# A change to a kernel

A Trainium2 kernel in Tile. Each change is traced through the code before it is run; then its result is given, and at the end why.

## The inputs

From the reference program:

~~~python
D_MODEL = 1024
BATCH = 1
SEQ = 512
DEPTH = 1
N_HEADS_RWKV = 8
HEAD_RWKV = 64
RWKV_WIDTH = N_HEADS_RWKV * HEAD_RWKV
LORA_W = 64
LORA_A = 64
LORA_G = 128
RWKV_GN_EPS = 64e-5
N_HEADS_NSA = 8
N_KV_GROUPS = 2
HEADS_PER_GROUP = N_HEADS_NSA // N_KV_GROUPS
HEAD_NSA = 64
NSA_Q_WIDTH = N_HEADS_NSA * HEAD_NSA
NSA_KV_WIDTH = N_KV_GROUPS * HEAD_NSA
CMP_BLOCK = 32
CMP_STRIDE = 16
CMP_HIDDEN = 128
SEL_BLOCK = 64
N_SELECT = 16
WINDOW = 512
Q_BLOCK = 128
N_BAND = WINDOW // Q_BLOCK + 1
NEG_INF = -1e30
FORCED_SCORE = 1e4
NUM_BUCKETS = 32
MAX_DISTANCE = 1024
N_GROUPS = 4
EXPERTS_PER_GROUP = 8
N_EXPERTS = N_GROUPS * EXPERTS_PER_GROUP
TOP_K_INNER = 2
D_EXPERT = 512
MOE_BLOCK = 128
ALPHA = (2 * DEPTH) ** 0.25
BETA = (8 * DEPTH) ** -0.25
LN_EPS = 1e-5
SHIFT_SPLITS = (RWKV_WIDTH, RWKV_WIDTH, RWKV_WIDTH, LORA_W, LORA_A, LORA_G)
SHIFT_WIDTH = 3 * RWKV_WIDTH + LORA_W + LORA_A + LORA_G
kernel_name = 'hybrid_rwkv7_nsa_hmoe_deepnorm'
~~~

The reference program's inputs, by name, type and shape:

~~~text
x: float32 [1, 512, 1024]
rel_bias: float32 [32, 8]
w_in: float32 [1, 1024, 5144]
shift_mu: float32 [1, 1792]
rw_w0: float32 [1, 512]
rw_w2: float32 [1, 64, 512]
rw_a0: float32 [1, 512]
rw_a2: float32 [1, 64, 512]
rw_g2: float32 [1, 128, 512]
rw_kk: float32 [1, 512]
rw_ka: float32 [1, 512]
rw_rk: float32 [1, 8, 64]
rw_ln_g: float32 [1, 512]
rw_ln_b: float32 [1, 512]
cmp_pe_k: float32 [1, 32, 64]
cmp_w1_k: float32 [1, 2048, 128]
cmp_w2_k: float32 [1, 128, 64]
cmp_pe_v: float32 [1, 32, 64]
cmp_w1_v: float32 [1, 2048, 128]
cmp_w2_v: float32 [1, 128, 64]
w_up_rwkv: float32 [1, 512, 1024]
w_up_nsa: float32 [1, 512, 1024]
w_out: float32 [1, 1024, 1024]
ln1_g: float32 [1, 1024]
ln1_b: float32 [1, 1024]
router_group_w: float32 [1, 1024, 4]
router_group_b: float32 [1, 4]
router_expert_w: float32 [1, 1024, 32]
router_expert_b: float32 [1, 32]
exp_w1: float32 [1, 32, 1024, 512]
exp_w3: float32 [1, 32, 1024, 512]
exp_w2: float32 [1, 32, 512, 1024]
ln2_g: float32 [1, 1024]
ln2_b: float32 [1, 1024]
~~~

## The kernel

This version passes the check below. Parts that the changes do not touch are left out, as marked.

~~~python
import math
from contextlib import ExitStack, nullcontext
import numpy as np
import concourse.bass as bass
import concourse.tile as tile
from concourse import mybir
from concourse._compat import with_exitstack
F32 = mybir.dt.float32
F32R = mybir.dt.float32r
BF16 = mybir.dt.bfloat16
I32 = mybir.dt.int32
AF = mybir.ActivationFunctionType
ALU = mybir.AluOpType
AX = mybir.AxisListType
PSUM = bass.MemoryType.PSUM
DRAM = bass.MemoryType.DRAM
S = 512
D = 1024
NT = S // 128
KD = D // 128
CH = 64
NCH = S // CH
DECAY_C = math.exp(-0.5)
NEG = -1e30
ALPHA = 2.0 ** 0.25
LN_EPS = 1e-5
GN_EPS = 64e-5
T2, T4, T2N = 9, 7, 7
LAT = 2.5
QLAT = 9.0
HOP = 0.8
NZ = 5
LAG = 1.3
NWARM, EARLY, WOFF, FINE = 2, 7, 2, 9
PAIRS, PQ, LF0, LASTF, SC = 11, 2, 2, 1, 2
LASTC, HALFAT = 256, 6
T5_STARTS = [16, 21, 27, 35, 46, 59, 77, 99, 128, 166, 216, 280, 363, 470, 609]
def _const_layout():
    lay, off = {}, 0
    for n, w in (("ident", 128), ("iota64", 64), ("rev32", 32), ("slot", 4), ("tok", 4), ("ones64", 128), ("ones2", 2), ("ma", 64),
                 ("mr", 64), ("lvl", 2 * 64), ("m16", 64), ("eye16", 256), ("rowm", 4), ("t5", 640), ("tri", 128)):
        lay[n] = (off, w)
        off += w
    return lay, off
CL, CW = _const_layout()
CM, CF = CL["ones64"][0], CL["t5"][0]
def _consts():
    c = np.zeros((128, CW), np.float32)
    def put(n, a):
        o, w = CL[n]
        c[:a.shape[0], o:o + w] = a
# ... lines 52 to 80 left out
    def __init__(self, nc, outs):
        self.nc, self.outs = nc, outs or {}
    def __call__(self, name, dst_fn, src):
        if name in self.outs:
            self.nc.sync.dma_start(dst_fn(self.outs[name]), src)
class PEQueue:
    def __init__(self, nc):
        self.e, self.us = nc.tensor, 0.0
    def matmul(self, out, lhsT, rhs, **kw):
        n = 1
        for s in rhs.shape[1:]:
            n *= s
        self.us += max(n, 256) / 2400 if rhs.dtype == F32R else max(4 * n, 128) / 2400
        return self.e.matmul(out, lhsT, rhs, **kw)
    def transpose(self, out, in_, idn):
        self.us += 0.11
        return self.e.transpose(out, in_, idn)
def run_streams(gens, pe):
    END = object()
# ... lines 100 to 103 left out
    while gens:
        c = [g for g in gens if g not in stuck and ready[g] <= clock]
        if not c:
            c = [g for g in gens if g not in stuck]
            assert c, "streams wait for each other"
            clock = min(ready[g] for g in c)
# ... lines 110 to 123 left out
def trunk_kernel(ctx, tc, I, cst, out, dbg_outs=None, stop=None):
# ... lines 125 to 129 left out
    constm = ctx.enter_context(tc.tile_pool(name="constm", bufs=1))
    csm = constm.tile([128, CM], F32, name="csm")
    nc.scalar.dma_start(csm[:, 0:128], cst[:, 0:128])
    keep = ctx.enter_context(tc.tile_pool(name="keep", bufs=1))
    frs = ctx.enter_context(ExitStack())
    wp = ctx.enter_context(tc.tile_pool(name="wp", bufs=1))
    ws = wp.tile([128, 4, 1024], F32, name="ws", tag="wu")
    wps = ctx.enter_context(ExitStack())
    wq = wps.enter_context(tc.tile_pool(name="wq", bufs=1))
    mix = ctx.enter_context(ExitStack())
    const = mix.enter_context(tc.tile_pool(name="const", bufs=1))
    csf = const.tile([128, CF - CM], F32, name="csf")
    def C(n):
        o, w = CL[n]
        return csm[:, o:o + w] if o < CM else csf[:, o - CM:o - CM + w]
    ident = C("ident")
    epsln = constm.tile([128, 2], F32, name="epsln")
    nc.gpsimd.memset(epsln[:, 0:1], LN_EPS)
    nc.gpsimd.memset(epsln[:, 1:2], GN_EPS)
    scr = ctx.enter_context(tc.tile_pool(name="dram", bufs=1, space=DRAM))
    yT = keep.tile([128, 2, 4, S], F32, name="yT", tag="k0")
    yrT, ynT = yT[:, 0], yT[:, 1]
    pst = ctx.enter_context(ExitStack())
    ps = pst.enter_context(tc.tile_pool(name="ps", bufs=1, space=PSUM))
    def bank(tag="w"):
        return ps.tile([128, 512], F32, name="ps_" + tag, tag=tag, bufs={"w": 3, "a": 2}.get(tag, 1))
    def bank_a():
        return bank("a")
    rw = mix.enter_context(tc.tile_pool(name="rw", bufs=1))
    nst = ctx.enter_context(ExitStack())
    ns = nst.enter_context(tc.tile_pool(name="ns", bufs=1))
    xh = keep.tile([128, KD, S], F32R, name="xh", tag="k1")
    xl = keep.tile([128, KD, S], F32R, name="xl", tag="k2")
    xin = []
    for t in range(NT):
        xt = rw.tile([128, D], F32, name="xin", tag="t4", bufs=T4)
        nc.sync.dma_start(xt, x2[t * 128:(t + 1) * 128])
        xin.append(xt)
    prow = const.tile([42, 128], F32, name="prow")
    PR = {}
# ... lines 170 to 178 left out
    prm = const.tile([128, 42], F32, name="prm")
    omm = const.tile([128, 14], F32, name="omm")
    def pr(n, j):
        return prm[:, PR[n] + j:PR[n] + j + 1]
    loads = []
    def load_split(pieces, raw3=None, eng=None, hi_eng=nc.scalar.copy):
        raw = wq.tile([128, 1024], F32, name="wraw", tag="wraw", bufs=2)
        loads.append(0)
        n = (len(loads) + WOFF) % 3
        hi, lo = (ws[:, 2 * n + m].bitcast(F32R) if n < 2 else wq.tile([128, 1024], F32R, name="w%d" % m, tag="w%d" % m) for m in range(2))
        for dst, src in pieces:
            nc.sync.dma_start(dst(raw), src)
        w = raw3 or 1024
        hi_eng(hi[:, :w], raw[:, :w])
        (eng or nc.gpsimd).tensor_sub(lo[:, :w], raw[:, :w], hi[:, :w].bitcast(F32))
        return hi, lo
    def kview(t, w):
        return t[:, :KD * w].rearrange("p (k c) -> p k c", k=KD)
    def zload(c0, w=128, **engs):
        return load_split([(lambda t: kview(t, w), w_in[:, c0:c0 + w].rearrange("(k p) c -> p k c", p=128))], KD * w, **engs)
    warm = rw.tile([128, 1], F32, name="warm")
# ... lines 200 to 205 left out
    for k in range(KD):
        if not k:
            first.append(zload(1536, eng=nc.vector, hi_eng=nc.vector.tensor_copy))
        nc.scalar.copy(xh[:, k, :], xps[k])
# ... lines 210 to 213 left out
    lora = const.tile([128, 512], F32, name="lora")
    nc.sync.dma_start(lora[0:64], I["rw_w2"][0])
    nc.sync.dma_start(lora[64:128], I["rw_a2"][0])
    g2 = const.tile([128, 512], F32, name="g2")
    nc.sync.dma_start(g2, I["rw_g2"][0])
    def parameters():
        p = bank()
        pe.transpose(p[:, 0:42], prow, ident[:42, :42])
        nc.scalar.copy(prm, p[:, 0:42])
        nc.gpsimd.tensor_scalar(omm, prm[:, 0:14], -1.0, 1.0, op0=ALU.mult, op1=ALU.add)
    def mm3(p, ah, al, bh, bl, kd=KD, apart=False):
        n = 0
        pairs = (ah, bh), (al, bh), (ah, bl)
        steps = [[(k, q)] for q in pairs for k in range(kd)] if apart else [[(k, q) for q in pairs] for k in range(kd)]
        for step in steps:
            for k, (a, b) in step:
                pe.matmul(p, a(k), b(k), start=n == 0, stop=n == 3 * kd - 1)
                n += 1
            yield 0.0
    def drain(g):
        for _ in g:
            pass
    done = set()
    zt = {}
    def zblock(key, guard, c0, post, w=128, load=None, late=None):
        def run(wt):
            hi, lo = kview(wt[0], w), kview(wt[1], w)
            p = bank()
            yield from mm3(p[:w], lambda k: hi[:, k, :], lambda k: lo[:, k, :], lambda k: xh[:, k, :], lambda k: xl[:, k, :],
                           apart=key == ("wa",))
            if late:
                yield from need(late)
            if key == ("wa",):
                parameters()
            post(p)
        return key, guard, load or (lambda: zload(c0, w)), run
    def shifted(p, blk, z):
        nc.scalar.activation(z, p, AF.Copy, scale=omm[:, blk:blk + 1])
        nc.vector.scalar_tensor_tensor(z[:, 1:], p[:, :S - 1], prm[:, blk:blk + 1], z[:, 1:],
                                       op0=ALU.mult, op1=ALU.add)
        return z
# ... lines 255 to 267 left out
    def need(*keys):
        while not set(keys) <= done:
            yield None
    def T2t(name):
        return rw.tile([128, S], F32, name=name, tag="t2", bufs=T2)
    def T4t(name, *shape):
        return rw.tile([128] + list(shape), F32, name=name, tag="t4", bufs=T4)
    def c3(t):
        return t.rearrange("p (c t) -> p c t", t=CH)
    def c4(t):
        return t.rearrange("p (m e t) -> p m e t", e=2, t=CH)
    def parts(c):
        b = 64 * (c % 2)
        return slice(b, b + 64), slice(64 - b, 128 - b)
    HS = (slice(0, 64), slice(64, 128))
    zwa = rw.tile([128, S], F32, name="zwa")
    sgl = rw.tile([128, S], F32, name="sgl")
    sts = [rw.tile([128, 128], F32, name="st%d" % i) for i in range(2)]
    for t in sts:
        nc.gpsimd.memset(t, 0.0)
    vpad = rw.tile([128, CH + S], F32, name="vpad")
    nc.gpsimd.memset(vpad[:, 0:CH], 0.0)
    PC = rw.tile([128, 2, NCH], F32, name="PC")
    one = rw.tile([128, CH], F32, name="one")
    nc.gpsimd.memset(one, 1.0)
    def post_wa(p):
        shifted(p, 12, zwa)
        nc.scalar.activation(zwa[0:64], zwa[0:64], AF.Tanh)
    def post_g(p):
        shifted(p, 13, sgl)
        nc.scalar.activation(sgl, sgl, AF.Sigmoid)
    def post_rkv(n, blk):
        def f(p):
            zt[n] = shifted(p, blk, vpad[:, CH:] if n == "v" else rw.tile([128, S], F32, name="z" + n, tag="z" + n, bufs=1))
        return f
# ... lines 303 to 311 left out
    def rwkv_a(j, R):
# ... lines 313 to 329 left out
        P = rw.tile([128, NCH, CH + 1], F32, name="P", tag="P", bufs=1)
# ... lines 331 to 339 left out
        rn = rw.tile([128, 8], F32, name="rn", tag="rn", bufs=1)
# ... lines 341 to 353 left out
        AR = T4t("AR", 4, 4, CH)
# ... lines 355 to 360 left out
        k2 = T2t("k2")
        nc.vector.tensor_scalar(k2, a, -1.0, pr("ka", j), op0=ALU.add, op1=ALU.mult)
        nc.vector.scalar_tensor_tensor(k2, k2, 1.0, k, op0=ALU.add, op1=ALU.mult)
        bb = T2t("bb")
        nc.gpsimd.tensor_mul(bb, kkn, a)
        BK = T4t("BK", 4, 4, CH)
# ... lines 367 to 374 left out
        QA = rw.tile([128, 2, NCH, CH], F32, name="QA", tag="QA", bufs=1)
        QR = T4t("QR", 2, NCH, CH)
# ... lines 377 to 392 left out
        d16 = rw.tile([128, 8, 16], F32, name="d16", tag="d16", bufs=1)
        nc.vector.tensor_reduce(d16, dg.rearrange("p q (k c) -> p q c k", c=16), axis=AX.X, op=ALU.add)
        s1 = scr.tile([8, 128, 16], F32, name="s1", tag="s1", bufs=2)
        nc.sync.dma_start(s1.rearrange("q p c -> p q c"), d16)
        Dm = rw.tile([64, 16, 16], F32, name="Dm", tag="d1k", bufs=1)
        nc.sync.dma_start(Dm.rearrange("p r c -> p (r c)"), s1.rearrange("q (a r) c -> (q a) (r c)", r=16))
        X = rw.tile([64, 2, 16, 16], F32, name="X16", tag="X16", bufs=1)
        nc.gpsimd.tensor_copy(X[:, 0], C("eye16")[0:64].rearrange("p (r c) -> p r c", c=16))
        tm = rw.tile([64, 16, 16], F32, name="tm16", tag="tm16", bufs=1)
# ... lines 402 to 411 left out
        BN = BKc
# ... lines 413 to 423 left out
        s2 = scr.tile([2, 64, 256], F32, name="s2", tag="s2", bufs=2)
        nc.sync.dma_start(s2.rearrange("w p x -> p w x"), X.rearrange("p w r c -> p w (r c)"))
        X2c = rw.tile([128, 16, 16], F32, name="x2c", tag="d1k", bufs=1)
        nc.sync.dma_start(X2c, s2.rearrange("w (q a) (r c) -> (a r) (w q) c", a=8, c=16))
        T = T2t("T").rearrange("p (q t) -> p q t", t=CH)
        TT = T2t("TT").rearrange("p (q t) -> p q t", t=CH)
# ... lines 430 to 437 left out
        UV = T4t("UV", NCH, 128)
        LV = T2t("LV").rearrange("p (m h t) -> p m h t", h=2, t=CH)
# ... lines 440 to 461 left out
        def lm(i):
            return C("lvl")[:, None, 64 * i:64 * i + 64].to_broadcast([128, 8, CH])
        def b8(p):
            return p.rearrange("p (q t) -> p q t", t=CH)
        Z = T2t("Z").rearrange("p (q t) -> p q t", t=CH)
# ... lines 467 to 487 left out
    def rwkv_b(j, R):
# ... lines 489 to 492 left out
        for c in range(NCH):
# ... lines 494 to 496 left out
            if c:
                pe.matmul(rp[:, 0:128], ARc[:, c, :], st, start=True, stop=True)
                rh = rw.tile([128, 2, CH], F32, name="rh", tag="rh", bufs=2)
# ... lines 500 to 509 left out
            if c < NCH - 1:
# ... lines 511 to 521 left out
                if c < NCH - 2:
                    sP = rw.tile([128, 128], F32, name="sP", tag="sP", bufs=2)
# ... lines 524 to 530 left out
        mu = rw.tile([128, 8], F32, name="gnm", tag="gnm", bufs=2)
# ... lines 532 to 537 left out
        va = rw.tile([128, 8], F32, name="gnv", tag="gnm", bufs=2)
# ... lines 539 to 558 left out
    rrow_d = scr.tile([8, 640], F32, name="rrow_d")
    rrep_d = [scr.tile([128, 2, 640], F32, name="rrep%d" % j) for j in range(4)]
    def t2n(name, *shape):
        return ns.tile([128] + list(shape), F32, name=name, tag="t2n", bufs=T2N)
    def repeat(j):
        nc.sync.dma_start(rrep_d[j], rrow_d[j::4][None].to_broadcast([128, 2, 640]))
    def strip(j):
        t = ns.tile([128, 2, S], F32, name="strip", tag="strip", bufs=2)
        r = rrep_d[j]
        nc.sync.dma_start(t, bass.AP(tensor=r.tensor, offset=r.offset + 127, ap=[[1279, 128], [640, 2], [1, S]]))
        return t
    def split2(p, name, dup, scale=1.0, W=S):
        lo = ns.tile([128, W], F32R, name=name + "l", tag=name + "l", bufs=1)
        st = [ns.tile([128, W], F32R, name=name + "h%d" % g, tag=name + "h%d" % g, bufs=1) for g in range(2)]
        for g in range(2):
            nc.scalar.activation(st[g][HS[g]], p[HS[g]], AF.Copy, scale=scale)
            nc.vector.scalar_tensor_tensor(lo[HS[g]], p[HS[g]], scale, st[g][HS[g]].bitcast(F32),
                                           op0=ALU.mult, op1=ALU.subtract)
        for g in range(2):
            nc.gpsimd.dma_start(st[g][HS[1 - g]], st[g][HS[g]] if dup else lo[HS[g]])
        return st, lo
    def post_copy(key, tag, rows, w, func=AF.Copy):
        def f(p):
            zt[key] = ns.tile([128, w], F32, name="zn", tag=tag, bufs=1)
            nc.scalar.activation(zt[key][:rows], p[:rows], func)
        return f
    def post_zc(n, tag):
        def f(p):
            zt["zc" + n] = ns.tile([128, 2, 256], F32, name="zc", tag=tag, bufs=1)
            nc.scalar.copy(zt["zc" + n], p.rearrange("p (i e) -> p e i", e=2))
        return f
    def post_k(n):
        def f(p):
            zt["k%d" % n] = split2(p, "k%d" % n, True)
        return f
    def post_q(p):
        zt["q"] = split2(p, "q", False, scale=0.125)[0]
# ... lines 596 to 599 left out
        def qload(j=j):
            return load_split([(lambda t, g=g: kview(t, 128)[:, :, HS[g]],
                                w_in[:, 1792 + 256 * g + 64 * j:1792 + 256 * g + 64 * j + 64].rearrange("(k p) c -> p k c", p=128))
                               for g in range(2)])
# ... lines 604 to 608 left out
    def nsa():
        t5 = ns.tile([33, 640], F32, name="t5c", tag="strip", bufs=2)
        rb = ns.tile([33, 8], F32, name="rb")
# ... lines 612 to 614 left out
        rrow = ns.tile([8, 640], F32, name="rrow", tag="strip", bufs=2)
# ... lines 616 to 622 left out
        for n in "kv":
# ... lines 624 to 633 left out
            pe0 = ns.tile([16, 128], F32, name="pe0", tag="pe0", bufs=1)
            nc.gpsimd.dma_start(pe0, I["cmp_pe_" + n][0].rearrange("(a e) d -> a (e d)", e=2))
            w2 = ns.tile([128, 64], F32, name="cw2", tag="cw2", bufs=1)
            nc.gpsimd.dma_start(w2, I["cmp_w2_" + n][0])
            w1 = []
            for hf in range(2):
                t = ns.tile([128, KD, 128], F32, name="cw1", tag="strip", bufs=2)
# ... lines 641 to 645 left out
            pe2 = ns.tile([128, 16], F32, name="pe2", tag="pe2", bufs=1)
            nc.vector.tensor_copy(pe2, p[:, 0:16])
            XAs = []
            for hf in range(2):
                XA = t2n("XA", 8, 2, 32)
# ... lines 651 to 664 left out
            hid = ns.tile([128, 2, 32], F32, name="hid", tag="hid", bufs=1)
# ... lines 666 to 668 left out
            if n == "k":
                for g in range(2):
                    pe.matmul(p[HS[g], 0:32], w2, hid[:, g, :], start=True, stop=True)
                kcT = ns.tile([128, 32], F32, name="kcT")
                nc.vector.tensor_copy(kcT, p[:, 0:32])
                kch, kcl = split2(p[:, 0:32], "kc", True, W=32)
            else:
                for g in range(2):
                    pe.matmul(p[32 * g:32 * g + 32, 0:64], hid[:, g, :], w2, start=True, stop=True)
                vc = ns.tile([64, 64], F32, name="vc")
# ... lines 679 to 681 left out
        V = []
# ... lines 683 to 687 left out
        gs = ns.tile([128, 4, 24], F32, name="gs")
        nc.vector.tensor_copy(gs, p[:, 0:96].rearrange("p (i h) -> p i h", i=4))
        done.add("gs")
        def values(n):
            yield from need(("v%d" % n,))
            vt = zt["v%d" % n]
            p = bank()
            for i in range(4):
                pe.transpose(p[:, 128 * i:128 * i + 128], vt[:, 128 * i:128 * i + 128], ident)
            t = ns.tile([128, 4, 128], F32, name="V%d" % n)
            nc.vector.tensor_copy(t, p.rearrange("p (i d) -> p i d", i=4))
            V.append(t)
            done.add("V%d" % n)
            yield 0.0
        yield from values(0)
        def cmp_scores(j, R):
# ... lines 704 to 719 left out
            m = ns.tile([128, 2, 4], F32, name="cm", tag="cm", bufs=2)
# ... lines 721 to 732 left out
        def cmp_transpose(j, R, Pc):
            p = bank()
            for i in range(4):
                pe.transpose(p[0:64, 128 * i:128 * i + 128], Pc[:, i].rearrange("p g c -> p (g c)"), ident)
            PcT = t2n("PcT", S)
            nc.scalar.copy(PcT[0:64], p[0:64])
            return PcT
        def cmp_pv(j, R, PcT):
            R["o"] = bank("o")
            for g in range(2):
                gp = slice(32 * g, 32 * g + 32)
                pe.matmul(R["o"][HS[g], :], vc[gp, :], PcT[gp, :], start=True, stop=False, tile_position=(32 * g, 64 * g))
        def scores(j, R, br, i):
            if j == 0 and br == 1 and i == 0:
                yield from values(1)
                yield from need(("k1",))
# ... lines 749 to 757 left out
            for g, p in enumerate(ps2):
                pt = t2n("pt", S)
                sm = ns.tile([128, 2], F32, name="sm", tag="sm", bufs=6)
# ... lines 761 to 766 left out
                pts.append(pt)
            if (br, i) == (0, 1) and j < 3:
                repeat(j + 1)
            if (br, i) == (1, 1):
# ... lines 771 to 776 left out
        def transposes(j, R, pts, br, i):
            tps = []
            for g in range(2):
                p = bank()
                for kb in range(i + 1):
                    pe.transpose(p[:, 128 * kb:128 * kb + 128], pts[g][:, 128 * kb:128 * kb + 128], ident)
                tp = t2n("tp", 4, 128)
                (nc.scalar.copy if g else nc.vector.tensor_copy)(
                    tp[:, :i + 1], p[:, :128 * i + 128].rearrange("p (b q) -> p b q", q=128))
                tps.append(tp)
            return tps
        def pv(j, R, tps, br, i):
            for kb in range(i + 1):
                for g in range(2):
                    pe.matmul(R["o"][HS[g], 128 * i:128 * i + 128], V[br][:, kb, HS[g]], tps[g][:, kb, :], start=False,
                              stop=br == 1 and i == 3 and kb == 3)
            if (br, i) == (1, 3):
                nc.scalar.copy(ynT[:, j, :], R["o"])
                dbg("y_nsaT", lambda o: o[128 * j:128 * j + 128], ynT[:, j, :])
        units = []
        for j in range(4):
            R = {}
# ... lines 799 to 801 left out
        for s in range(len(units) + 2):
            first = s >= len(units) or units[s][2] is cmp_scores
            def score():
                j, R, f, _, _, a = units[s]
                res[s] = yield from f(j, R, *a)
                yield 0.0
            if not first:
                yield from score()
            if 0 <= s - 2:
                j, R, _, _, f, a = units[s - 2]
                f(j, R, res.pop(s - 2), *a)
            if 0 <= s - 1 < len(units):
                j, R, _, f, _, a = units[s - 1]
                res[s - 1] = f(j, R, res[s - 1], *a)
            if first and s < len(units):
                yield 0.0
                yield from score()
            yield LAT
        nst.close()
        st = yst.enter_context(tc.tile_pool(name="yn", bufs=1))
        zt["ynh"] = st.tile([128, 4, S], F32R, name="ynh")
        zt["ynl"] = st.tile([128, 4, S], F32R, name="ynl")
# ... lines 824 to 827 left out
        zt["keep2"] = ctx.enter_context(tc.tile_pool(name="keep2", bufs=1, side="right"))
        zt["tn"] = zt["keep2"].tile([128, KD, S], F32, name="tn", tag="k3")
        done.add("yn")
    yst = ctx.enter_context(ExitStack())
    zg_d = scr.tile([KD, 128, S], F32, name="zg_d")
    def post_gate_rw(m):
        def f(p):
            t = const.tile([128, S], F32, name="zg", tag="zg", bufs=1)
            nc.scalar.copy(t, p)
            nc.sync.dma_start(zg_d[m], t)
        return f
    def post_gate_n(m):
        def f(p):
            zt["sg"] = zt["st"].tile([128, S], F32, name="sg", tag="sg", bufs=2)
            nc.scalar.activation(zt["sg"], p, AF.Sigmoid)
        return f
    def up_block(m):
        def load():
            return load_split([(lambda t, g=g: t[64 * g:64 * g + 64, 0:512].rearrange("p (k c) -> p k c", k=4),
                                I["w_up_nsa"][0][256 * g:256 * g + 256, 128 * m:128 * m + 128].rearrange("(k p) c -> p k c", p=64))
                               for g in range(2)], 512)
        def run(wt):
            p = bank()
            yield from mm3(p, lambda k: wt[0][:, 128 * k:128 * k + 128], lambda k: wt[1][:, 128 * k:128 * k + 128],
                           lambda k: zt["ynh"][:, k], lambda k: zt["ynl"][:, k], kd=4)
            nc.vector.tensor_mul(zt["tn"][:, m], zt["sg"], p)
        return ("up", m), {"yn"}, load, run
# ... lines 855 to 859 left out
    def pools_up():
        yst.close()
        mix.close()
        mp = zt["mp"] = ctx.enter_context(tc.tile_pool(name="mp", bufs=1, side="right"))
        zt["mh"] = mp.tile([128, KD, S], F32R, name="mh")
        zt["ml"] = mp.tile([128, KD, S], F32R, name="ml")
        m2 = m2st.enter_context(tc.tile_pool(name="m2", bufs=1))
        zt["yrh"] = m2.tile([128, 4, S], F32R, name="yrh")
        zt["yrl"] = m2.tile([128, 4, S], F32R, name="yrl")
# ... lines 869 to 871 left out
        xp = zt["xp"] = ctx.enter_context(tc.tile_pool(name="xp", bufs=1, side="right"))
        zt["x1"] = xp.tile([128, NT, D], F32, name="x1", tag="x1")
        zt["lnst"] = xp.tile([128, NT, 2, 6], F32, name="lnst")
        zt["ring"] = [ctx.enter_context(tc.tile_pool(name="ring" + n, bufs=1, side="right")) for n in "ab"]
        zt["m2"] = m2
    def merge_block(m):
        def load():
            return load_split([(lambda t: t[:, 0:512].rearrange("p (k c) -> p k c", k=4),
                                I["w_up_rwkv"][0][:, 128 * m:128 * m + 128].rearrange("(k p) c -> p k c", p=128))], 512, nc.vector)
# ... lines 881 to 900 left out
    def merged_parts(m):
        nc.scalar.copy(zt["mh"][:, m], zg[m])
        nc.vector.tensor_sub(zt["ml"][:, m], zg[m], zt["mh"][:, m].bitcast(F32))
    def gate(m):
        t = zt["m2"].tile([128, S], F32, name="zg2", tag="zg2", bufs=4)
        nc.sync.dma_start(t, zg_d[m])
        return t
    def wo_src(c, kh):
        return I["w_out"][0][512 * kh:512 * kh + 512, 256 * c:256 * c + 256].rearrange("(k p) c -> p k c", p=128)
    def wo_mm(p, hi, lo, kh, t):
        ts = slice(128 * t, 128 * t + 128)
        for k in range(4):
            n = 0
            for a, b in ((zt["mh"], hi), (zt["mh"], lo), (zt["ml"], hi)):
                pe.matmul(p, a[:, 4 * kh + k, ts], b[:, 256 * k:256 * k + 256], start=kh + k + n == 0,
                          stop=kh == 1 and k == 3 and n == 2)
                n += 1
    def out_block(c, kh):
        def load():
            return load_split([(lambda t: t.rearrange("p (k c) -> p k c", k=4), wo_src(c, kh))], eng=nc.vector)
# ... lines 921 to 939 left out
    todo, units, slots = list(order), {}, []
    def usrc(n, e):
        return (W1, W3, W2)[n][e].rearrange("(p k) f -> p k f", k=4 if n == 2 else KD)
    def unit(shape, dt=F32):
        pool, tag = slots[0]
        pool = zt.get(pool, pool) if isinstance(pool, str) else pool
        slots.append(slots.pop(0))
        return pool.tile(shape, dt, name="wu", tag=tag)
    def ushape(k):
        return [128, 4, 1024] if k[0] == 2 else [128, KD, 512]
    def prefetch(n):
        for _ in range(n):
            if todo:
                k = todo.pop(0)
                units[k] = unit(ushape(k))
                nc.sync.dma_start(units[k], usrc(*k))
    def quarter(k, q):
        m = ushape(k)[1] // 4
        nc.sync.dma_start(units[k][:, m * q:m * q + m], usrc(*k)[:, m * q:m * q + m])
    def into(t, n=0):
        k = todo.pop(n)
        units[k] = t.rearrange("p k f -> p (k f)").rearrange("p (k f) -> p k f", k=ushape(k)[1])
        return k
    def prefetch_into(ts):
        half = begun[:]
        ks = [begun.pop() if begun else into(t) for t in ts]
        slots.extend(slots[:2])
        del slots[:2]
        for q in range(4):
            for k in ks:
                if k not in half or q < 2:
                    quarter(k, q)
    def prefetch_pair():
# ... lines 973 to 977 left out
        else:
            q = [(LF0, 0, 512), (LASTF, 512, 1024 - LASTC), (LASTF, 1024 - LASTC, 1024)] if not m else [(4, 0, 512), (4, 512, 1024)]
            pieces = [(f, f + n, c0, c1) for n, c0, c1 in q for f in range(0, 4, n)]
        for k in ks:
            units[k] = unit(ushape(k))
        for k0, k1, c0, c1 in pieces:
            for k in ks:
                nc.sync.dma_start(units[k][:, k0:k1, c0:c1], usrc(*k)[:, k0:k1, c0:c1])
    def early_loads():
        slots.extend([(keep, "k1"), (keep, "k2"), (zt["ring"][0], "wu"), (keep, "k0"), (zt["keep2"], "k3"), (zt["ring"][1], "wu"), ("ringw", "wu")])
        for k in order[:EARLY]:
            if k == order[HALFAT]:
                first_half()
            todo.remove(k)
            units[k] = unit(ushape(k))
            for q in range(4):
                if k != order[0] or q < 2:
                    quarter(k, q)
                if q % 2:
                    yield
    def first_half():
        half = zt["half"] = hst.enter_context(tc.tile_pool(name="half", bufs=1)).tile([128, 4, 512], F32, name="half")
        nc.sync.dma_start(half, usrc(*order[0])[:, 4:])
        begun.append(into(units[order[0]], todo.index(order[EARLY + 3])))
        for q in (2, 3):
            quarter(begun[0], q)
# ... lines 1004 to 1006 left out
    def early():
        next(el, None)
# ... lines 1009 to 1011 left out
    def chain(f):
        for j in range(4):
            yield from f(j, Rs[j])
# ... lines 1015 to 1021 left out
    pers = ctx.enter_context(tc.tile_pool(name="pers", bufs=1, side="right"))
    lnx = frs.enter_context(tc.tile_pool(name="lnx", bufs=1, side="right"))
    def sm(name, *shape, dt=F32):
        return pers.tile([128] + list(shape), dt, name=name, bufs=1)
    V_ = nc.vector
    wr = lnx.tile([128, KD, 36], F32, name="wr")
    nc.sync.dma_start(wr[:, :, 0:4], I["router_group_w"][0].rearrange("(k p) g -> p k g", p=128))
    nc.sync.dma_start(wr[:, :, 4:36], I["router_expert_w"][0].rearrange("(k p) g -> p k g", p=128))
    br = lnx.tile([128, 36], F32, name="br")
# ... lines 1031 to 1040 left out
    zt["ringw"] = ctx.enter_context(tc.tile_pool(name="ringw", bufs=1))
# ... lines 1042 to 1054 left out
    tri = lnx.tile([128, 128], F32, name="tri")
# ... lines 1056 to 1062 left out
    def table(func):
        nc.scalar.activation(warm2, epsln[:, 0:1], func)
    def first_max(oh, vals, m, r, n):
        V_.scalar_tensor_tensor(oh, vals, m, rev[:, 0:n], op0=ALU.is_equal, op1=ALU.mult)
        V_.tensor_reduce(r, oh, axis=AX.X, op=ALU.max)
    def mt(t, i):
        return mx[:, t, i:i + 1]
# ... lines 1070 to 1073 left out
    gbT = lnx.tile([128, 16], F32, name="gbT")
    nc.scalar.copy(gbT, p[:, 0:16])
    wrb = lnx.tile([128, KD, 36], F32, name="wrb")
    ones = lnx.tile([128, 128], F32, name="ones")
    wsum = lnx.tile([128, 72], F32, name="wsum")
# ... lines 1079 to 1083 left out
    wrs, lgb = (lnx.tile([128, 36], F32, name=n) for n in ("wrs", "lgb"))
    lv = lnx.tile([128, NT, 36], F32, name="lv")
    def logit_sums():
        p = bank("u")
        pe.matmul(p[:, 0:72], ones, wsum, start=True, stop=True)
        nc.scalar.copy(wrs, p[:, 0:36])
        V_.tensor_add(lgb, p[:, 36:72], br)
    pl = bank("r")
    def transposes(t, hf):
        xT = lnx.tile([128, 4, 128], F32, name="xT", tag="xT", bufs=2)
        p = bank_a()
        for k in range(4):
            pe.transpose(p[:, 128 * k:128 * k + 128], x1[:, t, 512 * hf + 128 * k:512 * hf + 128 * k + 128], ident)
        nc.scalar.copy(xT, p.rearrange("p (k t) -> p k t", k=4))
        return xT
    def logits(t, hf, xT):
        for k in range(4):
            mm = pe.matmul(pl[:, 36 * t:36 * t + 36], xT[:, k], wr[:, 4 * hf + k], start=t + hf + k == 0,
                           stop=t == NT - 1 and hf == 1 and k == 3, skip_group_check=True)
        return mm
    def router(t):
# ... lines 1105 to 1118 left out
    def place(t):
        p = bank("u")
        for q in range(t + 1):
            pe.matmul(p[:, 0:32], trib if q == t else oneb, selb[:, q], start=q == 0, stop=q == t)
        last = V_.scalar_tensor_tensor(posm[:, t], p[:, 0:32], 1.0, selb[:, t], op0=ALU.add, op1=ALU.mult)
        nc.scalar.copy(pos[:, t], p[:, 0:32])
        return last
# ... lines 1126 to 1139 left out
    def stats(t, p):
        xs = x1[:, t, 512:]
        V_.scalar_tensor_tensor(xs, xs, ALPHA, p, op0=ALU.mult, op1=ALU.add)
        V_.bn_stats(lnst[:, t, 1], xs)
        V_.bn_aggr(lmv[:, t], lnst[:, t].rearrange("p n s -> p (n s)"))
        nc.scalar.activation(lsd[:, t], lmv[:, t, 1:2], AF.Sqrt, bias=epsln[:, 0:1])
        V_.reciprocal(lsd[:, t], lsd[:, t])
        V_.scalar_tensor_tensor(nmu[:, t], lmv[:, t, 0:1], -1.0, lsd[:, t], op0=ALU.mult, op1=ALU.mult)
        V_.scalar_tensor_tensor(lv[:, t], wrs, nmu[:, t], lgb, op0=ALU.mult, op1=ALU.add)
    def normed(t):
        nc.scalar.activation(x1[:, t], x1[:, t], AF.Identity, scale=lsd[:, t], bias=nmu[:, t])
        nc.scalar.dma_start(xn_d[128 * t:128 * t + 128], x1[:, t])
    xn_d = scr.tile([S, D], F32, name="xn_d")
    table(AF.Sqrt)
    for t in range(NT):
# ... lines 1155 to 1160 left out
        logits(t, 0, xa)
        if not t:
            logit_sums()
        wo_mm(p[:, 256:], *wo2[1], 1, t)
# ... lines 1165 to 1181 left out
    G_ = {}
    def places(e0, ts):
        if e0 not in G_:
            G_[e0] = pers.tile([128, NT, 4, 64], F32R, name="G", tag="G")
        for t in ts:
            V_.tensor_tensor(G_[e0][:, t], posm[:, t, e0:e0 + 4, None].to_broadcast([128, 4, 64]),
                             C("iota64")[:, None, :].to_broadcast([128, 4, 64]), op=ALU.is_equal)
    me = ctx.enter_context(tc.tile_pool(name="me", bufs=1, side="right"))
    places(0, range(NT - 1))
    pk = [bank(b) for b in "wo"]
    def gather_first(t):
        for n in range(2):
            pe.matmul(pk[n], G_[0][:, t, 0:2].rearrange("p e s -> p (e s)").bitcast(F32), x1[:, t, 512 * n:512 * n + 512],
                      start=t == 0, stop=t == NT - 1)
# ... lines 1196 to 1201 left out
            mm = pe.matmul(p[:, 0:256], x1[:, 0, 0:128], x1[:, 0, 0:256], start=True, stop=True)
    places(0, [NT - 1])
    with tc.issue_after(mm.ins):
        gather_first(NT - 1)
    def evacuate(xe, k, p):
        if k % 2:
            return V_.tensor_scalar(xe[:, k], p, gq[:, 0, k:k + 1], gq[:, 1, k:k + 1], op0=ALU.mult, op1=ALU.add)
        else:
            return nc.scalar.activation(xe[:, k], p, AF.Identity, scale=gq[:, 0, k:k + 1], bias=gq[:, 1, k:k + 1])
    def xtile():
        return me.tile([128, KD, 128], F32, name="xe", tag="xe", bufs=3)
    def row_indices(v, n):
        f, idx = (me.tile([128, 1], d, name="ix%d" % j, tag="ix%d" % j, bufs=2) for j, d in enumerate((F32, I32)))
        V_.tensor_scalar(f[0:n], v, 0.0, 4096.0, op0=ALU.is_equal, op1=ALU.mult)
        V_.scalar_tensor_tensor(idx[0:n], v, -1.0, f[0:n], op0=ALU.add, op1=ALU.add)
        return idx
    def gather_rows(v, n):
        idx = row_indices(v, n)
        xg = me.tile([128, D], F32, name="xg", tag="xg", bufs=2)
        nc.gpsimd.memset(xg[0:n], 0.0)
        nc.gpsimd.indirect_dma_start(out=xg[0:n], out_offset=None, in_=xn_d,
                                     in_offset=bass.IndirectOffsetOnAxis(ap=idx[0:n, 0:1], axis=0),
                                     bounds_check=S - 1, oob_is_err=False)
        return xg
    def slot_sums(i, c0, c1):
        G, o = G_[4 * (i // 2)], 2 * (i % 2)
        p = bank()[:, 0:c1 - c0]
        for t in range(NT):
            pe.matmul(p, G[:, t, o:o + 2, :].rearrange("p e s -> p (e s)"), wsp[:, t, i, c0:c1], start=t == 0,
                      stop=t == NT - 1)
        return p
    def pair(i):
        p = slot_sums(i, 0, 6)
        wv = me.tile([128, 2], F32, name="wv", tag="wv", bufs=5)
        for a in range(2):
            hp = slice(64 * a, 64 * a + 64)
            V_.tensor_copy(wv[hp, 1:2], p[hp, 2 * a + 1:2 * a + 2])
            V_.tensor_add(wv[hp, 0:1], p[hp, 2 * a:2 * a + 1], wv[hp, 1:2])
        wvs[i] = wv[:, 0:1]
        if i > 1:
            xgs[i] = gather_rows(p[:, 4:5], 128)
    def turn(xg, xe, n=128):
        last = None
        for h in range(2):
            p = bank()
            for k in range(4):
                pe.transpose(p[:, 128 * k:128 * k + n], xg[0:n, 4 * h + k::KD], ident[:n, :n])
            for k in range(4):
                e = evacuate(xe, 4 * h + k, p[:, 128 * k:128 * k + n])
                last = last if k % 2 else e
        return last
    xes = {0: xtile()}
    xg = me.tile([128, D], F32, name="xg", tag="xg", bufs=2)
    nc.scalar.copy(xg[:, 0:512], pk[0])
    V_.tensor_copy(xg[:, 512:1024], pk[1])
    ia = turn(xg, xes[0])
    wvs, xgs = {}, {}
    xgs[1] = gather_rows(slot_sums(1, 4, 6)[:, 0:1], 128)
    with tc.issue_after(ia.ins), tc.issue_after(iv.ins):
        for t in range(NT):
            weights(t)
    cnt = sm("cnt", 32)
    def lists():
        p = bk("w")
        for t in range(NT):
            pe.transpose(p[0:32, 128 * t:128 * t + 128], posm[:, t], ident)
        nc.scalar.copy(posT[0:32], p[0:32])
        p = bk("w")
        for q in range(NT):
            pe.matmul(p[:, 0:32], oneb, selb[:, q], start=q == 0, stop=q == NT - 1)
        V_.tensor_copy(cnt, p[:, 0:32])
    def overflow_lists():
        ext, one32, ends, off = (sm(n, 32) for n in ("ext", "one32", "ends", "off"))
        V_.tensor_scalar(ext, cnt, 64.0, None, op0=ALU.is_gt)
        for b in range(2, 8):
            V_.scalar_tensor_tensor(ext, cnt, 64.0 * b, ext, op0=ALU.is_gt, op1=ALU.add)
        V_.memset(one32, 1.0)
        V_.tensor_tensor_scan(ends, one32, ext, 0.0, op0=ALU.mult, op1=ALU.add)
        toti = sm("toti", 1, dt=I32)
        V_.tensor_copy(toti, ends[:, 31:32])
        V_.tensor_sub(off, ends, ext)
        V_.tensor_scalar(off, off, -1.0, 64.0, op0=ALU.add, op1=ALU.mult)
        qo = mle
        V_.tensor_add(qo, pos, off[:, None, :].to_broadcast([128, NT, 32]))
        V_.tensor_scalar(qo, qo, 1.0, None, op0=ALU.add)
        V_.scalar_tensor_tensor(qo, pos, 64.0, qo, op0=ALU.is_ge, op1=ALU.mult)
        qp = sm("qp", 2, NT)
        for n, o in ((0, o1), (1, o2)):
            V_.tensor_mul(wse, qo, o)
            V_.tensor_reduce(qp[:, n], wse, axis=AX.X, op=ALU.add)
        return ends, toti, qp
    banks = {"w": ["w"], "h": ["a", "a", "o"], "y": ["r", "u"]}
    def bk(tag):
        t = banks[tag].pop(0)
        banks[tag].append(t)
        return bank(t)
    HALVES = [slice(0, 512), slice(512, 1024)]
    PARTS = [slice(0, 512), slice(512, 1024 - LASTC), slice(1024 - LASTC, 1024)]
    def add_sum(t, n, p):
        xs = x1[:, t, PARTS[n]]
        return V_.scalar_tensor_tensor(xs, xs, 1.0, p, op0=ALU.mult, op1=ALU.add, accum_out=xsum[:, t, n:n + 1])
    def scatter(n, add=None, ts=range(NT), cols=HALVES):
        w = cols[n].stop - cols[n].start
        for t in ts:
            p = bk("w")[:, 0:w]
            pe.matmul(p, ST[:, 128 * t:128 * t + 128], yh[:, 0:w], start=True, stop=False)
            pe.matmul(p, ST[:, 128 * t:128 * t + 128], yl[:, 0:w], start=False, stop=True)
            if add is None:
                V_.tensor_add(x1[:, t, cols[n]], x1[:, t, cols[n]], p)
            else:
                add(t, n, p)
    def row(m, n):
        p = bk("w")
        for k in range(4):
            r = 8 * m + 4 * n + k
            pe.matmul(p[:, 128 * k:128 * k + 128], ident[0:16, r:r + 1].to_broadcast([16, 128]), gb1[0:16], start=True, stop=True)
        return p
    def residual(n):
        g, b = row(0, n), row(1, n)
        for t in range(NT):
            xs = x1[:, t, 512 * n:512 * n + 512]
            V_.scalar_tensor_tensor(xs, xs, ALPHA, g, op0=ALU.mult, op1=ALU.mult)
            V_.scalar_tensor_tensor(xs, b, ALPHA, xs, op0=ALU.mult, op1=ALU.add)
    def fmajor(p):
        return p.rearrange("p (q f) -> p f q", f=4)
    def overflow(ends, toti, qp):
        wu, sl = unit([128, 4096]), unit([128, 1792])
        tot = nc.values_load(toti[0:1, 0:1], min_val=0, max_val=15)
        cur = sm("cur", 1)
        V_.memset(cur, 0.0)
        with tc.For_i(0, tot, 1):
            em = sm("em", 32)
            V_.tensor_scalar(em, ends, 64.0, cur, op0=ALU.mult, op1=ALU.is_le)
            ei = sm("ei", 1)
            V_.tensor_reduce(ei, em, axis=AX.X, op=ALU.add)
            eii = sm("eii", 1, dt=I32)
            V_.tensor_copy(eii, ei)
            er = nc.sync.value_load(eii[0:1, 0:1], min_val=0, max_val=31)
            ioc = sm("ioc", 64)
# ... lines 1341 to 1345 left out
            Gw = pers.tile([128, NT, 64], F32, name="Gw", tag="G")
# ... lines 1347 to 1349 left out
                pe.matmul(p[0:64, 0:1], Gw[:, t], C("tok")[:, t:t + 1], start=t == 0, stop=t == NT - 1)
            xe = sl[:, 0:512].rearrange("p (k s) -> p k s", k=KD)
            turn(gather_rows(p[0:64, 0:1], 64), xe, 64)
            hs = []
            for W in (W1, W3):
                w = wu.rearrange("p (k f) -> p k f", k=KD)
                nc.sync.dma_start(w, W[bass.ds(er, 1)].rearrange("e (p k) f -> p (e k) f", k=KD))
                p = bk("h")
                for k in range(KD):
                    pe.matmul(p[0:64], xe[:, k], w[:, k], start=k == 0, stop=k == KD - 1)
                hs.append(p)
            h = sl[0:64, 512:1024].rearrange("p (f q) -> p f q", f=4)
            nc.scalar.activation(h, fmajor(hs[0][0:64]), AF.Silu)
            V_.tensor_mul(h, h, fmajor(hs[1][0:64]))
            p = bk("w")
            for f in range(4):
                pe.transpose(p[:, 64 * f:64 * f + 64], h[:, f], ident[:64, :64])
            hT = sl[:, 1024:1280].rearrange("p (f s) -> p f s", f=4)
            nc.scalar.copy(hT, p[:, 0:256].rearrange("p (f s) -> p f s", f=4))
            p = bk("w")
            for n in range(2):
                for t in range(NT):
                    pe.matmul(p[0:64, 0:1], Gs[:, n, t], wt[:, n, t], start=n + t == 0, stop=n + t == NT)
            wv = sm("wvs", 1)
            V_.tensor_copy(wv[0:64], p[0:64, 0:1])
            p = bk("w")
            for t in range(NT):
                pe.transpose(p[0:64, 128 * t:128 * t + 128], Gw[:, t], ident)
            ST = mh.tile([64, S], F32, name="STs", tag="h")
            V_.tensor_copy(ST, p[0:64])
            w = wu.rearrange("p (k f) -> p k f", k=4)
            nc.sync.dma_start(w, W2[bass.ds(er, 1)].rearrange("e (p k) f -> p (e k) f", k=4))
            ysl = sl[0:64, 0:1024]
            for n in range(2):
                cs = slice(512 * n, 512 * n + 512)
                p = bk("h")
                for f in range(4):
                    pe.matmul(p[0:64], hT[:, f], w[:, f, cs], start=f == 0, stop=f == 3)
                nc.scalar.activation(ysl[:, cs], p[0:64], AF.Copy, scale=wv[0:64])
            for t in range(NT):
                for n, cs in enumerate(PARTS):
                    p = bk("w")[:, 0:cs.stop - cs.start]
                    pe.matmul(p, ST[:, 128 * t:128 * t + 128], ysl[:, cs], start=True, stop=True)
                    add_sum(t, n, p)
            V_.tensor_scalar(cur, cur, 64.0, None, op0=ALU.add)
    def slot_places(es):
        p = bk("w")
        for a in range(2):
            pe.matmul(p[64 * a:64 * a + 64], idb[0:32, es[a]:es[a] + 1].to_broadcast([32, 64]), posT[0:32], start=True, stop=True)
        ST = mh.tile([128, S], F32R, name="ST", tag="ST")
        V_.tensor_scalar(ST, p, C("slot")[:, 0:1], None, op0=ALU.is_equal)
        return ST
    def after(ins):
        return tc.issue_after(ins.ins) if ins else nullcontext()
    for i in range(16):
        es = (2 * i, 2 * i + 1)
        xe = xes.pop(i)
        end = i == 15
        hs = []
        for n in range(2):
            w = [units.pop((n, e)) for e in es]
            p = bk("h")
            for k in range(KD):
                for a in range(2):
                    wk = zt["half"][:, k - 4] if i + n + a == 0 and k > 3 else w[a][:, k]
                    m3 = pe.matmul(p[64 * a:64 * a + 64], xe[:, k, 64 * a:64 * a + 64], wk, start=k == 0, stop=k == KD - 1)
            hs.append(p)
            if not i and not n:
                residual(0)
            if end and not n:
                scatter(1)
                wv, ST = wvs.pop(i), slot_places(es)
            if i > PAIRS:
                prefetch_pair() if todo else None
            elif i > FINE:
                prefetch(2)
            else:
                prefetch_into(w)
        if not i:
            hst.close()
            mh = ctx.enter_context(tc.tile_pool(name="mh", bufs=1))
        h = mh.tile([128, 4, 128], F32, name="h", tag="h")
        nc.scalar.activation(h, fmajor(hs[0]), AF.Silu)
        V_.tensor_mul(h, h, fmajor(hs[1]))
        if i and not end:
            with tc.issue_after(m3.ins):
                scatter(1, None, range(SC))
        elif not i:
            lists()
            pair(0)
            pair(1)
        p = bk("w")
        for f in range(4):
            pe.transpose(p[:, 128 * f:128 * f + 128], h[:, f], ident)
        hT = mh.tile([128, 4, 128], F32, name="hT", tag="h")
        nc.scalar.copy(hT, p.rearrange("p (f s) -> p f s", f=4))
        if i and not end:
            scatter(1, None, range(SC, NT))
            wv, ST = wvs.pop(i), slot_places(es)
        if not i:
            wv, ST = wvs.pop(i), slot_places(es)
            residual(1)
        if i < 15:
            xes[i + 1] = xtile()
            turn(xgs.pop(i + 1), xes[i + 1])
        if i % 2 == 0 and i < 14:
            places(2 * i + 4, range(NT))
            pair(i + 2)
            pair(i + 3)
        if i == 1:
            over = overflow_lists()
        w = [units.pop((2, e)) for e in es]
        cols = PARTS if end else HALVES
        for n, cs in enumerate(cols):
            last = n == len(cols) - 1
            m = cs.stop - cs.start
            p = bk("y")[:, 0:m]
            with after(mm if n else None):
                for f in range(4):
                    for a in range(2):
                        mm = pe.matmul(p[64 * a:64 * a + 64], hT[:, f, 64 * a:64 * a + 64], w[a][:, f, cs], start=f == 0, stop=f == 3)
            if last and end:
                overflow(*over)
            elif n and not end:
                scatter(0)
            yh = mh.tile([128, 512], F32R, name="yh", tag="yh")
            yl = mh.tile([128, 512], F32R, name="yl", tag="yl")
            nc.scalar.activation(yh[:, 0:m], p, AF.Identity, scale=wv)
            if last and end:
                nc.scalar.activation(warm2, yh[:, 0:1].bitcast(F32), AF.Sqrt, scale=0.0, bias=epsln[:, 0:1])
            V_.scalar_tensor_tensor(yl[:, 0:m], p, wv, yh[:, 0:m].bitcast(F32), op0=ALU.mult, op1=ALU.subtract)
            if end and not last:
                scatter(n, add_sum, cols=PARTS)
        if i > PAIRS:
            prefetch_pair() if todo else None
        else:
            prefetch(2)
        if i == 14:
            lnq = unit([128, 2, D])
            for n, v in enumerate(("ln2_g", "ln2_b")):
                nc.sync.dma_start(lnq[:, n], I[v][0:1].to_broadcast([128, D]))
    yo = unit([128, NT, D])
    pieces = [HALVES, [slice(0, D)], [slice(0, D)], HALVES]
    last = {}
    def order(eng, fn, *a, **k):
        if eng in last:
            with tc.issue_after(last[eng].ins):
                last[eng] = fn(*a, **k)
        else:
            last[eng] = fn(*a, **k)
    def mean(t, n, p):
        order("v", add_sum, t, n, p)
        y = yo[:, 0]
        if t == 2:
            order("v", V_.reciprocal, lsd[:, 0], lsd[:, 0])
            order("v", V_.tensor_mul, nmr, nmu[:, 0], lsd[:, 0])
        order("v", V_.tensor_scalar, nmu[:, t], xsum[:, t, 0:1], xsum[:, t, 2:3], -1.0 / D, op0=ALU.add, op1=ALU.mult)
        if t == 2:
            order("a", nc.scalar.activation, y, x1[:, 0], AF.Identity, scale=lsd[:, 0], bias=nmr)
            for cs in pieces[0]:
                order("p", nc.gpsimd.tensor_mul, y[:, cs], y[:, cs], lnq[:, 0, cs])
                order("p", nc.gpsimd.tensor_add, y[:, cs], y[:, cs], lnq[:, 1, cs])
        sq = me.tile([128, D], F32, name="sq", tag="xe", bufs=3)
        order("a", nc.scalar.activation, sq, x1[:, t], AF.Square, bias=nmu[:, t], accum_out=lsd[:, t])
        order("a", nc.scalar.activation, lsd[:, t], lsd[:, t], AF.Sqrt, scale=1.0 / D, bias=epsln[:, 0:1])
    V_.tensor_add(xsum[:, :, 0], xsum[:, :, 0], xsum[:, :, 1])
    scatter(2, mean, cols=PARTS)
    for t in range(1, NT):
        y = yo[:, t]
        order("v", V_.scalar_tensor_tensor, y, x1[:, t], nmu[:, t], lnq[:, 0], op0=ALU.add, op1=ALU.mult)
        order("v", V_.reciprocal, lsd[:, t], lsd[:, t])
        for cs in pieces[t]:
            order("v", V_.scalar_tensor_tensor, y[:, cs], y[:, cs], lsd[:, t], lnq[:, 1, cs], op0=ALU.mult, op1=ALU.add)
    for t, n in ((1, 0), (0, 0), (2, 0), (0, 1), (3, 0), (3, 1)):
        order("s", nc.sync.dma_start, out[128 * t:128 * t + 128, pieces[t][n]], yo[:, t, pieces[t][n]])
_INS = ['x', 'rel_bias', 'w_in', 'shift_mu', 'rw_w0', 'rw_w2', 'rw_a0', 'rw_a2', 'rw_g2', 'rw_kk', 'rw_ka', 'rw_rk',
# ... lines 1526 to 1528 left out
def kernel(**inputs):
# ... lines 1530 to 1534 left out
    aps = {k: nc.dram_tensor(k, a.shape, mybir.dt.from_np(a.dtype), kind="ExternalInput").ap()
           for k, a in arrays.items()}
    out = nc.dram_tensor("out_0_dram", (1, S, D), F32, kind="ExternalOutput").ap()
# ... lines 1538 to 1543 left out
~~~

## The check

Each version is built for the chip and then run in the instruction-level simulator with its race detector on. The run must end, and the outputs must be finite and agree with the reference within bounds. A version can fail by a data race, a semaphore race, a deadlock, NaN or inf, wrong values, a read of memory that it has not written, or a refusal by the build. The simulator fills memory that was never written with NaN and refuses most reads of bytes that still belong to an earlier tile. Tile gives a tile its slot at its first write; tiles of one tag take their slots in the order in which the code first writes them, while other ready work may be reordered; a deadlock over slots is found when the kernel is built. The race detector takes semaphore waits and drains, with what follows from them, as order. Queue order serves between TensorE's matmuls and transposes, except in the row-tile case below; on another engine it does not order a compute instruction's write after an earlier compute instruction's read, whatever the distance. It also counts as data races, when nothing orders them, two engines on one PSUM bank and 32-partition quadrant, reads included; two matmuls from different row tiles of one tiling mode into one bank and quadrant; and two Pool instructions in which different Q7 cores both read or both write the same 16 partitions, the cores being counted from each operand's start partition. A wait on an engine's compute instruction covers its earlier compute instructions. Most reads of SBUF or PSUM bytes last written under another tensor's name are refused, padding included.

## Change 1, to the kernel above

~~~diff
--- before.py
+++ after.py
@@ -1266,11 +1266,11 @@
         for t in range(NT):
             pe.transpose(p[0:32, 128 * t:128 * t + 128], posm[:, t], ident)
         nc.scalar.copy(posT[0:32], p[0:32])
+    def overflow_lists():
         p = bk("w")
         for q in range(NT):
             pe.matmul(p[:, 0:32], oneb, selb[:, q], start=q == 0, stop=q == NT - 1)
         V_.tensor_copy(cnt, p[:, 0:32])
-    def overflow_lists():
         ext, one32, ends, off = (sm(n, 32) for n in ("ext", "one32", "ends", "off"))
         V_.tensor_scalar(ext, cnt, 64.0, None, op0=ALU.is_gt)
         for b in range(2, 8):
@@ -1414,8 +1414,10 @@
                     wk = zt["half"][:, k - 4] if i + n + a == 0 and k > 3 else w[a][:, k]
                     m3 = pe.matmul(p[64 * a:64 * a + 64], xe[:, k, 64 * a:64 * a + 64], wk, start=k == 0, stop=k == KD - 1)
             hs.append(p)
-            if not i and not n:
-                residual(0)
+            if i < 2 and not n:
+                residual(i)
+                if i:
+                    pair(1)
             if end and not n:
                 scatter(1)
                 wv, ST = wvs.pop(i), slot_places(es)
@@ -1437,7 +1439,6 @@
         elif not i:
             lists()
             pair(0)
-            pair(1)
         p = bk("w")
         for f in range(4):
             pe.transpose(p[:, 128 * f:128 * f + 128], h[:, f], ident)
@@ -1448,7 +1449,6 @@
             wv, ST = wvs.pop(i), slot_places(es)
         if not i:
             wv, ST = wvs.pop(i), slot_places(es)
-            residual(1)
         if i < 15:
             xes[i + 1] = xtile()
             turn(xgs.pop(i + 1), xes[i + 1])
~~~

### Trace

1. The diff, hunk by hunk.
   - Hunk 1: the count block (one `bk("w")` tile, four matmuls of `oneb` with `selb`, copy to `cnt`) moves from `lists()` to the head of `overflow_lists()`.
   - Hunk 2: `residual(1)` and `pair(1)` now stand in trip i=1, after the n=0 matmuls. `residual(0)` stays in i=0.
   - Hunk 3: `pair(1)` leaves trip i=0 after `pair(0)`.
   - Hunk 4: `residual(1)` leaves trip i=0.
   - Touched: PSUM tag "w" (3 slots), `cnt`, `x1[:, t, 512:]`, tag "wv" (5 slots), `G_[0]` under tag "G", `wsp`.

2. Hunk 1. Does anyone read `cnt` before its new write? The printed readers are `V_.tensor_scalar(ext, cnt, 64.0, ...)` and the `is_gt` loop after it, both now behind the copy in the same function. `overflow_lists()` runs once, at `if i == 1`. Its matmul group goes start q=0 to stop q=3 into one tile. The allocation of `selb` and `oneb` is in left-out lines, so their lifetime cannot be traced; no printed line between i=0 and i=1 rewrites them. `lists()` still writes `posT` before `slot_places` in i=0.

3. Hunks 2 and 4, `residual(1)`. The right half of `x1` must be scaled by ALPHA before any expert sum is added. In i=0, the n=1 pass calls `scatter(0)`, which adds into columns 0:512, already scaled by `residual(0)`. The first add into 512:1024 is `scatter(1, None, range(SC))` in i=1, after the n loop. `residual(1)` is called inside that loop, at n=0, so scaling still precedes the add. It takes two "w" tiles, g and b, with three slots available. That closes on the call order in i=1.

4. Is `wvs[1]` there in time? Its pop, `wv, ST = wvs.pop(i), slot_places(es)`, comes after the n loop of i=1, and `pair(1)` has run by then. The wv tiles are now written in order 0, 2, 3, 1. Pair 0's last readers are the i=0 evacuations; five slots hold all four. `xgs[1]` is made before the loop and `pair(1)` skips `gather_rows` because `i > 1` is false. No fault here.

5. What does the late `pair(1)` read? `slot_sums(1, 0, 6)` takes `G, o = G_[4 * (i // 2)], 2 * (i % 2)`, so `G_[0]` with o=2. The G tiles come from `pers.tile([128, NT, 4, 64], F32R, name="G", tag="G")`, and `pers` is opened with `bufs=1`; no bufs is passed here. There is one slot for every G.

6. Tag "G" by hand.
   - Before the loop: `places(0, ...)` writes `G_[0]` in the slot. Readers: `gather_first`, `slot_sums(1, 4, 6)`.
   - i=0: `pair(0)` reads `G_[0]`. Formerly `pair(1)` did too, right after it. Then `places(2 * i + 4, range(NT))` is `places(4, ...)`, whose first write claims the single slot for `G_[4]`. `pair(2)` and `pair(3)` read `G_[4]`.
   - i=1: `pair(1)` now reads `G_[0]`.
   - i=2: `places(8)`, then pairs 4 and 5; i=12: `places(28)`, pairs 14 and 15. Those stay in step.
   So the first write of `G_[4]` needs the release of `G_[0]`, which depends on every accessor, including the four matmuls of the moved `pair(1)`.

7. Could those matmuls simply be issued ahead of `places(4)`? Their inputs `G_[0]` and `wsp` are already used by pairs 0 and 1's earlier sums. Their output is `bank()[:, 0:c1 - c0]`, a "w" tile. Tiles of tag "w" are first written in code order. Before it in that order stands the `bank()` tile of `pair(2)`, whose first write is the matmul reading `G_[4][:, 0, 0:2, :]`. That one needs the DVE `is_equal` write of `G_[4]`.
   The cycle: `G_[4]` write waits for the slot of `G_[0]`; the slot waits for `pair(1)`'s matmuls; their "w" tile waits behind `pair(2)`'s "w" tile; that tile's first write waits for `G_[4]`. Three "w" slots do not help, since the first-write order still stands. Nothing else can free the one G slot.

8. Would it instead be a stale read giving wrong values or a refused read? That needs the slot handed over while `G_[0]` has a reader outstanding. The release depends on all accessors, so the handover never happens and the build meets the cycle first.

9. Remaining place: the end trip's conditions are unchanged, as `i < 2` is false at 15, and `over` is still set at i=1.

10. Weighing: the count move and residual move hold on the printed order. The late `pair(1)` across `places(4)` closes a cycle on tags "G" and "w" that does not depend on timing. The forecast is a deadlock over slots, found while the kernel is built.

Verdict before the run: it deadlocks (chance of passing: 3 in 100).

### Result

The version deadlocked.

~~~text
DeadlockException: Deadlock detected!
Tile wu_6741 (needed by I-6742, InstDMACopy from kernel.py::955) is waiting for a slot of tag 'wu' (without tag= or offset=, a tile's tag is its name) of pool 'ringa' (bufs=1); all of that tag's slots are held by wu_5409.
Tile wu_6743 (needed by I-6744, InstDMACopy from kernel.py::955) is waiting for a slot of tag 'k0' of pool 'keep' (bufs=1); all of that tag's slots are held by wu_5532.
Tile wu_6406 (needed by I-6407, InstDMACopy from kernel.py::955) is waiting for a slot of tag 'k1' of pool 'keep' (bufs=1); all of that tag's slots are held by wu_5179.
Tile wu_6408 (needed by I-6409, InstDMACopy from kernel.py::955) is waiting for a slot of tag 'k2' of pool 'keep' (bufs=1); all of that tag's slots are held by wu_5288.
Tile wu_6595 (needed by I-6596, InstDMACopy from kernel.py::955) is waiting for a slot of tag 'wu' (without tag= or offset=, a tile's tag is its name) of pool 'ringw' (bufs=1); all of that tag's slots are held by wu_5554.
Tile G_6116 (needed by I-6117, InstTensorTensor from kernel.py::1187) is waiting for a slot of tag 'G' (without tag= or offset=, a tile's tag is its name) of pool 'pers' (bufs=1); all of that tag's slots are held by G_5890.
Tile xg_6529 (needed by I-6530, InstMemset from kernel.py::1221) is waiting for a slot of tag 'xg' (without tag= or offset=, a tile's tag is its name) of pool 'me' (bufs=2); all of that tag's slots are held by xg_6135, xg_6154.
Tile yh_6197 (needed by I-6199, InstActivation from kernel.py::1477) is waiting for a slot of tag 'yh' (without tag= or offset=, a tile's tag is its name) of pool 'mh' (bufs=1); all of that tag's slots are held by yh_6168.
Tile wu_6597 (needed by I-6598, InstDMACopy from kernel.py::955) is waiting for a slot of tag 'wu' (without tag= or offset=, a tile's tag is its name) of pool 'wp' (bufs=1); all of that tag's slots are held by wu_5813.
[cut]
~~~

## Trying a fix

Steps 6 and 7 found this fault. G_6116, written by I-6117 at kernel.py::1187, is `G_[4]`; G_5890, holding the sole "G" slot, is `G_[0]`, kept by trip 1's `pair(1)`. That call can go directly before `places(4, ...)`, which keeps it deferred.

~~~diff
--- before.py
+++ after.py
@@ -1417,6 +1417,4 @@
             if i < 2 and not n:
                 residual(i)
-                if i:
-                    pair(1)
             if end and not n:
                 scatter(1)
@@ -1454,4 +1452,6 @@
             turn(xgs.pop(i + 1), xes[i + 1])
         if i % 2 == 0 and i < 14:
+            if not i:
+                pair(1)
             places(2 * i + 4, range(NT))
             pair(i + 2)
~~~

The last reader of `G_[0]` now precedes the first write of `G_[4]`, and its "w" tile precedes that of `pair(2)`, so the cycle is gone. The "wv" order returns to 0, 1, 2, 3 within five slots. `residual(1)` still precedes the first right-half add and holds two of three "w" slots. What remains is the lifetime of `selb`, `oneb` and `gb1`, allocated in left-out lines, which likely reaches trip 1. Chance of passing: 90 in 100.

The patched version passed the check.

The run confirms that the build now ends and that the outputs pass; it was not run on a chip. The patch cures the fault. It gives up the change's place for `pair(1)` in trip i=1 and keeps a shorter deferral, within trip i=0, past that trip's `turn`. The count and `residual(1)` moves stay. The forecast guessed at left-out lines for `selb`, `oneb` and `gb1`; the pass bears the guess out for this check. No run tested the count move and the `residual(1)` move apart.

## Why change 1 failed

The rule comes from the tile rules and decides the case: a tile keeps its slot until all its accessors are done, so with one slot every read of the old tile has to be done before the first write of the next, and must not wait for anything that needs that write. Before the change, `pair(1)` stood right after `pair(0)` in trip i=0, ahead of `places(2 * i + 4, range(NT))`, and that call order protected the slot.

On a chip. The build stops while the instructions are being ordered, so no program exists and nothing reaches a chip.

The trace in hindsight. The forecast of the trace was right. Steps 5 to 7 decided it. The message confirms the "G" wait; the printed part has no "w" line, so the "w" order as the closing edge stays likely. The doubt about the count block in step 2, which rested on left-out lines for `selb` and `oneb`, is settled for this check, and the finding on `residual(1)` in step 3 is borne out, by the patched version, which keeps both moves. No second fault showed.

To carry over. When a read through a dictionary of rotating tiles is moved later, work out which tile its index picks and whether a first write of the next tile in a one-slot tag now stands before it. Then check whether the moved read waits for anything that needs that next tile, such as an output tile queued, in its own tag, behind one that needs it.
